# A change to a kernel

A Trainium2 kernel in Tile for eight cores. Each change is traced through the code before it is run; then its result is given, and at the end why.

## The inputs

From the reference program:

~~~python
D_MODEL = 1024
BATCH = 1
SEQ = 1024
DEPTH = 2
CHUNK = 64
NORM_EPS = 1e-6
A_HEAD_DIM = 64
A_WIDTH = D_MODEL // 2
A_HEADS = A_WIDTH // A_HEAD_DIM
A_DECAY_LORA = 64
A_ICLR_LORA = 64
A_VRES_LORA = 32
A_GATE_LORA = 128
A_GN_EPS = 64e-5
B_HEAD_DIM = 128
B_WIDTH = D_MODEL // 2
B_HEADS = B_WIDTH // B_HEAD_DIM
B_CONV = 4
EVEN_IN = 3 * A_WIDTH + 4 * B_WIDTH + 2 * B_HEADS
MIX_WIDTH = A_WIDTH + B_WIDTH
C_HEAD_DIM = 64
C_HEADS = D_MODEL // C_HEAD_DIM
C_WIDTH = C_HEADS * C_HEAD_DIM
C_WINDOW_CHUNKS = 8
C_MAX_REL = 256
D_FF = 4 * D_MODEL
PLE_DIM = 256
N_EVEN = (DEPTH + 1) // 2
N_ODD = DEPTH // 2
kernel_name = 'hybrid_rwkv7_gdn_chunkattn_trunk'
~~~

The reference program's inputs, by name, type and shape, before any split over the cores:

~~~text
x: bfloat16 [1, 1024, 1024]
p: bfloat16 [2, 1, 1024, 256]
norm_mix_g: bfloat16 [2, 1024]
norm_ffn_g: bfloat16 [2, 1024]
even_w_in: bfloat16 [1, 1024, 3592]
rwkv_mu_proj: bfloat16 [1, 3, 512]
rwkv_mu_lora: bfloat16 [1, 3, 1024]
rwkv_w0: bfloat16 [1, 512]
rwkv_w1: bfloat16 [1, 1024, 64]
rwkv_w2: bfloat16 [1, 64, 512]
rwkv_a0: bfloat16 [1, 512]
rwkv_a1: bfloat16 [1, 1024, 64]
rwkv_a2: bfloat16 [1, 64, 512]
rwkv_g1: bfloat16 [1, 1024, 128]
rwkv_g2: bfloat16 [1, 128, 512]
rwkv_k_k: bfloat16 [1, 512]
rwkv_k_a: bfloat16 [1, 512]
rwkv_r_k: bfloat16 [1, 8, 64]
rwkv_ln_g: bfloat16 [1, 512]
rwkv_ln_b: bfloat16 [1, 512]
rwkv_v_mu: bfloat16 [0, 1024]
rwkv_v0: bfloat16 [0, 512]
rwkv_v1: bfloat16 [0, 1024, 32]
rwkv_v2: bfloat16 [0, 32, 512]
gdn_conv_w: bfloat16 [1, 4, 1536]
gdn_a_log: bfloat16 [1, 4]
gdn_dt_bias: bfloat16 [1, 4]
gdn_norm_g: bfloat16 [1, 128]
even_w_out: bfloat16 [1, 1024, 1024]
attn_w_qkv: bfloat16 [1, 1024, 3072]
attn_q_g: bfloat16 [1, 64]
attn_k_g: bfloat16 [1, 64]
attn_rel_bias: bfloat16 [1, 16, 513]
attn_w_out: bfloat16 [1, 1024, 1024]
mlp_w1: bfloat16 [2, 1024, 4096]
mlp_w2: bfloat16 [2, 4096, 1024]
ple_w_proj: bfloat16 [2, 256, 1024]
ple_norm_g: bfloat16 [2, 1024]
ple_w_gate: bfloat16 [2, 1024, 1024]
~~~

## The kernel

This version passes the check below. Parts that the changes do not touch are left out, as marked.

~~~python
import math
import numpy as np
import concourse.bass as bass
from concourse import mybir
AF = mybir.ActivationFunctionType
ALU = mybir.AluOpType
AX = mybir.AxisListType
BF = mybir.dt.bfloat16
FH = mybir.dt.float16
F32 = mybir.dt.float32
FR = mybir.dt.float32r
ALL = [list(range(8))]
# ... lines 13 to 29 left out
    same = (t[:, None] // 64) == (t[None, :] // 64)
# ... lines 31 to 48 left out
class Emit:
    def __init__(self, tc, ins, outs):
        self.tc, self.nc, self.ins, self.outs = tc, tc.nc, ins, outs
# ... lines 52 to 60 left out
    def pst(self, shape=(128, 512), dt=F32):
        if self.psx is not None:
            self.flip ^= 1
            if self.flip:
                return self.psx.tile(list(shape), dt, name="ps", tag="psx")
        return self.psp.tile(list(shape), dt, name="ps", tag="ps")
    def piece(self, key, pool, gate=None):
        nc, ins = self.nc, self.ins
        nm, i, q = key
        t = pool.tile([128, 8, 1024], BF, name="wst", tag="wst")
        if gate is not None:
            nc.gpsimd.tensor_copy(t[0:1, 0, 0:1], gate)
        if nm == "wo0":
            for h in range(2):
                nc.sync.dma_start(out=t[h * 64:h * 64 + 64], in_=ins["even_w_out"][0, h * 512:h * 512 + 512, :].rearrange("(r p) n -> p r n", p=64))
            return t
        if nm == "w1":
            src = ins["mlp_w1"][i].rearrange("(k p) n -> p k n", p=128)[:, :, q * 1024:(q + 1) * 1024]
        elif nm == "w2":
            src = ins["mlp_w2"][i, q * 1024:(q + 1) * 1024, :].rearrange("(k p) n -> p k n", p=128)
        elif nm == "wg":
            src = ins["ple_w_gate"][i].rearrange("(k p) n -> p k n", p=128)
        else:
            src = ins["attn_w_out"][0].rearrange("(k p) n -> p k n", p=128)
        nc.sync.dma_start(out=t[:], in_=src)
        return t
# ... lines 87 to 97 left out
        ps = self.pst((128, 1024), FH)
# ... lines 99 to 103 left out
    def setup(self):
        nc, ins, cp = self.nc, self.ins, self.cp
# ... lines 106 to 109 left out
        ch = cp.tile([128, h.shape[1]], FH, name="ch")
# ... lines 111 to 116 left out
        self.id16 = ch[:, 0:128]
# ... lines 118 to 120 left out
        self.blk16 = ch[:, o:o + 128]
# ... lines 122 to 135 left out
    def bcast_row(self, pool, src, n, nm, eng=None):
# ... lines 137 to 139 left out
    def load_a(self, pa):
        nc, ins, pid = self.nc, self.ins, self.pid
        B, C1 = self.B, self.C1
# ... lines 143 to 146 left out
        wA = self.wA = pa.tile([128, 8, 322], BF, name="wA")
# ... lines 148 to 150 left out
        ld = nc.sync.dma_start
# ... lines 152 to 188 left out
        ld(out=wa2[0:64, 0:64], in_=ins["rwkv_w2"][0])
        ld(out=wa2[64:128, 64:128], in_=ins["rwkv_a2"][0])
        g2 = self.g2 = B.tile([128, 64], BF, name="g2")
        ld(out=g2[:], in_=ins["rwkv_g2"][0])
        wa0 = self.wa0 = B.tile([1, 4, 128], BF, name="wa0")
        for i, nm in enumerate(("rwkv_w0", "rwkv_a0")):
            ld(out=wa0[:, :, i * 64:i * 64 + 64], in_=ins[nm][0:1, :].unsqueeze(1).to_broadcast([1, 4, 64]))
        self.kaB = self.bcast_row(B, ins["rwkv_k_a"][0:1, :], 64, "kaB", nc.sync)
        self.rkB = self.bcast_row(B, ins["rwkv_r_k"][0], 64, "rkB", nc.sync)
        self.lngB = self.bcast_row(B, ins["rwkv_ln_g"][0:1, :], 64, "lngB", nc.sync)
# ... lines 199 to 204 stand in the diff
        for k in range(8):
            if eng == "v":
# ... lines 207 to 213 stand in the diff
        z = [pa.tile([128, 1027], FH, name=f"z{i}") for i in range(3)]
        z3 = pa.tile([128, 1025], FH, name="z3")
# ... lines 216 to 221 left out
        Bb = self.Bb = K.tile([128, 8, 2, 64], FH, name="Bb")
        Kb = self.Kb = K.tile([128, 8, 2, 64], FH, name="Kb")
        self.Kd = K.tile([128, 8, 2, 128], FH, name="Kd")
# ... lines 225 to 235 left out
        def scale(c):
# ... lines 237 to 297 left out
        def mix(j, h):
            zt, d = ((z3, self.rk), (z4, self.vg))[j]
            ps = self.pst()
            for i in range(4):
                t0 = (h * 4 + i) * 128
# ... lines 303 to 308 stand in the diff
                for k in range(8):
                    nc.tensor.matmul(pl[:, i * 128:(i + 1) * 128], w[:, k, i * 128:(i + 1) * 128], ho[:, k, o:o + 128], start=(o == 2 and k == 0), stop=(o == 1 and k == 7))
# ... lines 311 to 313 left out
        A.activation(tg[:], pl[:, 128:256], AF.Tanh, scale=0.5)
        V.tensor_copy(hm[64:128, 0:128], pl[64:128, 0:128])
        V.tensor_scalar(hm[:, 128:256], tg[:], 0.5, 0.5, op0=ALU.mult, op1=ALU.add)
        hid = self.hid = B.tile([128, 8, 256], FH, name="hid")
        with tc.collective(replica_groups=ALL, shared_outs=[hid[:]], sems=1) as cc:
            (recv,) = cc.sems
            inc = cc.remote_dma_broadcast_einops(hid[:], hm[:], remote_sem=recv, repeat="R p f -> S p R f")
# ... lines 321 to 345 left out
        def sumsq(i, hf):
            sq = pa.tile([128, 512], BF, name="gsq", tag="gsq", bufs=2)
            V.tensor_tensor(sq[:], s[i][:, hf * 512:hf * 512 + 512], s[i][:, hf * 512:hf * 512 + 512], op=ALU.mult)
            def mm():
                ps = self.pst()
                nc.tensor.matmul(ps[:], self.ones_bf[:], sq[:], start=True, stop=True)
                ln = self.lns[1 - i]
                A.activation(ln[:, hf, :], ps[:], AF.Ln, scale=0.25, bias=self.bias[:, 0:1])
            return mm
        r, k, v = self.rk[:, :, 0:64], self.rk[:, :, 64:128], self.vg[:, :, 0:64]
        self.V = v
# ... lines 357 to 385 stand in the diff
        ev[1]()
        conv(1, 1)
# ... lines 388 to 395 left out
                nc.tensor.matmul(psw[h][:, i * 128:(i + 1) * 128], hid[:, h * 4 + i, 0:128], self.wa2[:], start=False, stop=(i == 3), skip_group_check=True)
        psg = self.pst()
# ... lines 398 to 407 stand in the diff
        ev[0]()
        sgf = sg[:].rearrange("p c j -> p (c j)")
        pe = []
        for lhs in self.cr:
# ... lines 412 to 422 stand in the diff
        ps = self.pst()
        for c in range(8):
            nc.tensor.matmul(ps[:, c * 2:c * 2 + 2], z[2][0:66, 3 + c * 128:131 + c * 128], self.id16[0:66, 64:66], start=True, stop=True)
        psd = self.pst()
        for c in range(8):
            nc.tensor.matmul(psd[0:64, c * 2:c * 2 + 2], sg[:, c, :], self.co2r[:], start=True, stop=True)
# ... lines 429 to 432 left out
        V.tensor_scalar(y[:], ba[:, :, 1], al32[:, 1:2], None, op0=ALU.add)
        ny = C.tile([128, 8], F32, name="gny")
        V.scalar_tensor_tensor(ny[:], y[:], -1.0, y[:], op0=ALU.mult, op1=ALU.min)
        A.activation(eG[:], v3(pe[0][:]), AF.Exp)
        be = self.be = K.tile([128, 8], F32, name="be")
        A.activation(be[:], ba[:, :, 0], AF.Tanh, scale=0.5)
        A.activation(ny[:], ny[:], AF.Exp)
        ea = C.tile([128, 1], F32, name="gea")
        A.activation(ea[:], al32[:, 0:1], AF.Exp)
# ... lines 442 to 459 stand in the diff
        R16 = self.R16 = K.tile([64, 8, 128], FH, name="R16")
        A4 = K.tile([128, 8, 4, 128], FH, name="A4")
        self.ATr, self.Arb, Aak, self.Ark = [A4[:, :, i, :] for i in range(4)]
        BTs, pps = {}, {}
        def inner_t(c):
# ... lines 465 to 471 stand in the diff
                A.activation(BTs[c][:], ps[0:64, :], AF.Copy)
        def inner_m(c):
            BT = BTs[c]
            G.tensor_copy(R16[:, c, :], BT[:, 384:512].bitcast(F32))
            pm = self.pst()
            nc.tensor.matmul(pm[:, 0:256], BT[:, 0:128], BT[:, 256:512], start=True, stop=True)
            nc.tensor.matmul(pm[:, 256:512], BT[:, 128:256], BT[:, 256:512], start=True, stop=True)
# ... lines 479 to 492 left out
        nbe = self.nbe = K.tile([128, 8], F32, name="nbe")
# ... lines 494 to 509 left out
        def norm(i, hf):
            sl = slice(hf * 512, hf * 512 + 512)
# ... lines 512 to 521 left out
        E = self.gE = K.tile([128, 32], F32, name="gE")
# ... lines 523 to 548 left out
        for e in range(2):
            rr = slice(e * 64, e * 64 + 64)
            G.tensor_tensor(Kb[rr, :, e, :], k2[rr], eS[rr], op=ALU.mult)
        self.XR = XR = K.tile([128, 8, 128], FH, name="XR")
        G.tensor_copy(XR[:, :, 0:64], At[:].bitcast(F32))
        self.diagD = K.tile([64, 16, 64], F32, name="diagD")
        G.tensor_tensor(self.diagD[:], self.id16[0:64, 0:64].unsqueeze(1).to_broadcast([64, 16, 64]), D[:].unsqueeze(2).to_broadcast([64, 16, 64]), op=ALU.mult)
        bon = self.bon = B.tile([128, 8, 64], FH, name="bon")
        G.tensor_tensor(bon[:], r, k2[:], op=ALU.mult)
        ps = self.pst()
# ... lines 559 to 565 stand in the diff
        zs = []
        for i in range(5):
            zt = C.tile([128, 8, 128], FH, name="Z" + nm, tag="Z" + nm, bufs=2)
            zs.append(zt)
        nc.vector.tensor_tensor(TT[:], AT[:], self.m1.unsqueeze(1).to_broadcast([128, 8, 128]), op=ALU.mult)
        nc.vector.tensor_tensor(TT[:], TT[:], self.id16.unsqueeze(1).to_broadcast([128, 8, 128]), op=ALU.add)
        ps = self.pst((128, 1024), FH)
        for c in range(8):
            nc.tensor.transpose(ps[:, c * 128:(c + 1) * 128], TT[:, c, :], self.id16)
        nc.scalar.activation(T[:].rearrange("p c t -> p (c t)"), ps[:], AF.Copy)
        yield None
        for i, b in enumerate((2, 4, 8, 16, 32)):
            nb = 128 // (2 * b)
            Z = zs[i]
            v4 = lambda t, h: t[:].rearrange("p c (n two b) -> p c n two b", two=2, b=b)[:, :, :, h, :]
# ... lines 581 to 584 left out
            pv = lambda p: p[:].rearrange("p (c n b) -> p c n b", c=8, b=b)
            nc.vector.tensor_tensor(v4(Z, 0), pv(ps), self.zm[i].rearrange("p (n b) -> p n b", b=b).unsqueeze(1).to_broadcast([128, 8, nb, b]), op=ALU.mult)
            yield None
            if b < 32:
                pb = self.pst()
                for c in range(8):
                    sl = slice(c * 64, (c + 1) * 64)
                    nc.tensor.matmul(pb[:, sl], TT[:, c, :], v4(Z, 0)[:, c], start=True, stop=False)
                    nc.tensor.matmul(pb[:, sl], self.id16, v4(T, 0)[:, c], start=False, stop=True)
                nc.scalar.activation(v4(T, 0), pv(pb), AF.Copy)
# ... lines 595 to 602 stand in the diff
        nc = self.nc
        self.WU = WU = C.tile([128, 8, 128], FH, name="WU")
        for h in range(2):
            ps = self.pst()
# ... lines 607 to 613 stand in the diff
            ps = self.pst()
            for i in range(4):
                c = h * 4 + i
                nc.tensor.matmul(ps[0:64, i * 128:(i + 1) * 128], WU[:, c, 0:64], self.Bb[:, c].rearrange("p e j -> p (e j)"), start=True, stop=True)
            nc.vector.tensor_tensor(MT[:, h * 8:h * 8 + 8, :], self.diagD[:, h * 8:h * 8 + 8, :], ps[0:64, :].rearrange("p (c j) -> p c j", c=8), op=ALU.add)
            ps = self.pst()
            for i in range(4):
# ... lines 621 to 626 stand in the diff
        self.junk = C.tile([128, 64], BF, name="junkc")
        self.Ysum = C.tile([128, 8], F32, name="Ysum")
        self.Ysq = C.tile([128, 8], F32, name="Ysq")
        yield
    def rwkv_step(self, ch):
        nc = self.nc
        c, e = divmod(ch, 2)
# ... lines 634 to 646 stand in the diff
        if e == 1:
            nc.scalar.activation(self.Y[:, c, :], self.py[:], AF.Copy, accum_out=self.Ysum[:, c:c + 1])
            nc.scalar.activation(self.junk[:], self.py[:], AF.Square, accum_out=self.Ysq[:, c:c + 1])
    def post_prep(self, C):
        nc = self.nc
        B = self.B
        bc = lambda t: t[:].unsqueeze(1).to_broadcast([128, 8, 64])
        bon = self.bon
        nc.gpsimd.tensor_tensor(bon[:], bon[:], bc(self.rkB), op=ALU.mult)
        yield
        bs = B.tile([128, 8], F32, name="bs")
        nc.vector.tensor_reduce(bs[:], bon[:], axis=AX.X, op=ALU.add)
        self.G1 = G1 = B.tile([128, 8, 64], FH, name="G1")
        nc.gpsimd.tensor_tensor(G1[:], self.gg[:], bc(self.lngB), op=ALU.mult)
        yield
        self.BV = bv = B.tile([128, 8, 64], F32, name="bv")
        nc.gpsimd.tensor_tensor(bv[:], self.V, bs[:].unsqueeze(2).to_broadcast([128, 8, 64]), op=ALU.mult)
        self.SG = sg = B.tile([128, 8, 64], F32, name="sgate")
        nc.vector.scalar_tensor_tensor(sg[:], self.tgate[:], 1.0, self.gate, op0=ALU.add, op1=ALU.mult)
        ng = B.tile([128, 64], F32, name="ngh")
        nc.vector.tensor_scalar(ng[:], self.ngB[:], 0.5, None, op0=ALU.mult)
        yield
        nc.gpsimd.tensor_tensor(bv[:], bv[:], bc(self.lnbB), op=ALU.add)
        yield
        nc.gpsimd.tensor_tensor(bv[:], bv[:], self.gg[:], op=ALU.mult)
        yield
        nc.gpsimd.tensor_tensor(sg[:], sg[:], bc(ng), op=ALU.mult)
        yield
    def rwkv_out(self, C, h, dst):
        nc = self.nc
        cs = slice(h * 4, h * 4 + 4)
        sm, sq = self.Ysum[:, cs], self.Ysq[:, cs]
# ... lines 679 to 682 left out
        nc.vector.scalar_tensor_tensor(vr[:], sq, 1.0 / 64, vr[:], op0=ALU.mult, op1=ALU.subtract)
# ... lines 684 to 693 stand in the diff
        yield
    def gdn_pre(self, K, C):
        nc = self.nc
        qT, kT = self.qT, self.kT
        self.ATg = ATg = K.tile([128, 8, 128], FH, name="ATg")
        self.qkT = qkT = K.tile([128, 8, 128], FH, name="qkT")
        pk = [self.pst(), self.pst()]
        for c in range(8):
            t = slice(c * 128, (c + 1) * 128)
            nc.tensor.matmul(pk[c // 4][:, (c % 4) * 128:(c % 4) * 128 + 128], kT[:, t], kT[:, t], start=True, stop=True)
        for c in range(8):
            nc.vector.scalar_tensor_tensor(ATg[:, c, :], pk[c // 4][:, (c % 4) * 128:(c % 4) * 128 + 128], self.nbe[:, c:c + 1], self.Ds[:, c, :], op0=ALU.mult, op1=ALU.mult)
        yield
    def gdn_rows(self, K, C):
        nc = self.nc
        qT, kT, E, Kd, Dm, qkT = self.qT, self.kT, self.gE, self.Kd, self.Dm, self.qkT
        p3 = lambda p, n: p[:, 0:8 * n].rearrange("p (c j) -> p c j", c=8)
        b3 = lambda a, n: a.unsqueeze(2).to_broadcast([128, 8, n])
        self.XG = XG = K.tile([128, 8, 192], FH, name="XG")
        Kr = C.tile([128, 8, 128], FH, name="Kr")
        pk = self.pst((128, 1024), FH)
        for c in range(8):
            t = slice(c * 128, (c + 1) * 128)
# ... lines 717 to 723 stand in the diff
        yield
        pv = self.pst((128, 1024), FH)
        for c in range(8):
            nc.tensor.transpose(pv[:, c * 64:(c + 1) * 64], self.s2[:, c * 128:(c + 1) * 128], self.id16[0:64, 0:64])
        nc.scalar.activation(XG[:, :, 0:64], p3(pv, 64), AF.Copy, scale=0.5)
        yield
        pq = self.pst((128, 1024), FH)
        self.Qd = Qd = K.tile([128, 8, 128], FH, name="Qd")
# ... lines 732 to 734 left out
        for c in range(8):
            nc.scalar.activation(Qd[:, c, :], pq[:, c * 128:(c + 1) * 128], AF.Copy, scale=E[:, c:c + 1])
        yield
        nc.vector.tensor_tensor(Dm[:], Dm[:], self.le16.unsqueeze(1).to_broadcast([128, 8, 128]), op=ALU.mult)
        for h in range(2):
            p = self.pst()
            for i in range(4):
                t = slice((h * 4 + i) * 128, (h * 4 + i + 1) * 128)
# ... lines 743 to 748 stand in the diff
        for h in range(4):
            ps = self.pst()
# ... lines 751 to 793 stand in the diff
            nc.vector.tensor_tensor(self.dst_g[:, c, :], self.po[:], self.SG[:, c, :], op=ALU.mult)
            nc.scalar.activation(self.junk[:], self.po[:], AF.Square, accum_out=self.ossq[:, c:c + 1])
    def ffn(self, P, F, xr, gB, w1, w2, nm):
        nc = self.nc
        hn = P.tile([128, 1024], FH, name="hn", tag="hn")
        self.rms_rows(P, xr, gB, hn[:], "f" + nm)
# ... lines 800 to 814 left out
        pa, pb = self.pst(), self.pst()
# ... lines 816 to 821 left out
    def ple_load(self, i):
        nc, ins = self.nc, self.ins
        P = self.pp
        pt = P.tile([128, 256], BF, name="pt", tag="pt")
        nc.sync.dma_start(out=pt[:], in_=ins["p"][i, 0])
        wp = P.tile([128, 2, 1024], BF, name="wp", tag="wp")
        nc.sync.dma_start(out=wp[:], in_=ins["ple_w_proj"][i].rearrange("(k p) n -> p k n", p=128))
        pg = P.tile([128, 1024], BF, name="pg", tag="pg")
        nc.sync.dma_start(out=pg[:], in_=ins["ple_norm_g"][i:i + 1, :].to_broadcast([128, 1024]))
        return pt, wp, pg
    def ple_pre(self, i, ld):
        nc = self.nc
# ... lines 834 to 840 stand in the diff
        pT = P.tile([128, 256], FH, name="pT", tag="pT")
        nc.vector.tensor_copy(pT[:], ps[:, 0:256])
        pn = self.lp.tile([128, 1024], FH, name=f"pn{i}")
        ssq = P.tile([128, 2], F32, name="pssq", tag="pssq")
        p2 = [self.pst(), self.pst()]
        for n in range(2):
            for k in range(2):
                nc.tensor.matmul(p2[n][:], pT[:, k * 128:(k + 1) * 128], wp[:, k, n * 512:(n + 1) * 512], start=(k == 0), stop=(k == 1))
            junk = P.tile([128, 512], BF, name="junkp", tag="junkp")
            nc.scalar.activation(junk[:], p2[n][:], AF.Square, accum_out=ssq[:, n:n + 1])
        rs = P.tile([128, 1], F32, name="prs", tag="prs")
        nc.vector.tensor_tensor(rs[:], ssq[:, 0:1], ssq[:, 1:2], op=ALU.add)
        nc.vector.tensor_scalar(rs[:], rs[:], 4.0 / 1024, 4e-6, op0=ALU.mult, op1=ALU.add)
        nc.gpsimd.tensor_tensor(rs[:], rs[:], self.mhalf[:, 0:1], op=ALU.pow)
        for n in range(2):
            sl = slice(n * 512, (n + 1) * 512)
            nc.vector.scalar_tensor_tensor(pn[:, sl], p2[n][:], rs[:, 0:1], pg[:, sl], op0=ALU.mult, op1=ALU.mult)
        return pn
    def ple(self, P, xr, wg, pn):
# ... lines 860 to 864 left out
        for n in range(2):
# ... lines 866 to 869 left out
            sl = slice(n * 512, (n + 1) * 512)
# ... lines 871 to 873 left out
    def outproj(self, xr, yT, wo):
        nc = self.nc
        for n in range(2):
# ... lines 877 to 879 left out
            sl = slice(n * 512, (n + 1) * 512)
            nc.vector.tensor_tensor(xr[:, sl], xr[:, sl], ps[:], op=ALU.add)
    def attn_load(self):
        nc, ins, pid, cp, P = self.nc, self.ins, self.pid, self.lp, self.pp
        self.wa = cp.tile([128, 8, 384], BF, name="wa16")
        wsrc = ins["attn_w_qkv"][0].rearrange("(k p) n -> p k n", p=128)
        for i in range(3):
# ... lines 887 to 923 stand in the diff
        for i in range(2):
            o = P.tile([128, 1024], FH, name=f"aqk{i}")
            for hf in range(2):
# ... lines 927 to 929 left out
                sq = P.tile([128, 512], BF, name="asq", tag="asq", bufs=2)
                nc.scalar.activation(sq[:], ps[:], AF.Square)
# ... lines 932 to 943 left out
        V = P.tile([128, 8, 128], FH, name="aV")
# ... lines 945 to 950 left out
        for b in range(8):
# ... lines 952 to 954 left out
            for h in range(2):
# ... lines 956 to 967 left out
                pt = self.pst((128, 1024), FH)
# ... lines 969 to 972 left out
                po = self.pst()
# ... lines 974 to 976 left out
    def run(self):
        tc, nc, ins = self.tc, self.nc, self.ins
        from contextlib import ExitStack
        self.psx, self.flip = None, 0
        with ExitStack() as st:
            self.cp = cp = st.enter_context(tc.sbuf_pool(name="cp", bufs=1))
            self.psp = st.enter_context(tc.psum_pool(name="psp", bufs=4))
            if DEBUG:
                self.dbgp = st.enter_context(tc.sbuf_pool(name="dbgp", bufs=1))
            self.idbf = cp.tile([128, 128], BF, name="idbf")
            self.blkbf = cp.tile([128, 128], BF, name="blkbf")
            self.setup()
            with ExitStack() as sL, ExitStack() as sx:
# ... lines 990 to 1036 stand in the diff
                cc.wait_inc(recv, inc, acquire=[a2r[:]])
            with tc.sbuf_pool(name="wst2", bufs=4, reuse_waits="tile") as wB, tc.sbuf_pool(name="P", bufs=1, reuse_waits="tile") as P, tc.psum_pool(name="psa", bufs=2, reuse_waits="tile") as self.psa:
                g = a2r[0:1, 0, 0:1]
                w1_0 += [self.piece(("w1", 0, q), wB, g) for q in (2, 3)]
                w2_0 = [self.piece(("w2", 0, q), wB, g) for q in range(2)]
                s4 = P.tile([128, 4], F32, name="s4")
                s8 = P.tile([128, 8], F32, name="s8")
                nc.vector.tensor_tensor(s8[:].unsqueeze(2), a2r[:, :, 128:129], a2r[:, :, 128:129], op=ALU.mult)
                ss = s8[:].rearrange("p (h two) -> p h two", two=2)
                nc.vector.scalar_tensor_tensor(s4[:], ss[:, :, 0], 1e-6, ss[:, :, 1], op0=ALU.add, op1=ALU.add)
                nc.gpsimd.tensor_tensor(s4[:], s4[:], self.mhalf[:, 0:4], op=ALU.pow)
                yv = a2r[:, :, 64:128].rearrange("p (h two) d -> p h two d", two=2)
# ... lines 1049 to 1065 stand in the diff
                with tc.sbuf_pool(name="At", bufs=1, reuse_waits="tile") as A:
                    hn = P.tile([128, 1024], FH, name="hn", tag="hn")
                    ssq = P.tile([128, 1], F32, name="ssql1")
                    junk = P.tile([128, 1024], BF, name="junk", tag="junk")
                    nc.scalar.activation(junk[:], xr[:], AF.Square, accum_out=ssq[:])
                    nc.vector.tensor_scalar(ssq[:], ssq[:], 1.0 / 1024, 1e-6, op0=ALU.mult, op1=ALU.add)
                    nc.gpsimd.tensor_tensor(ssq[:], ssq[:], self.mhalf[:, 0:1], op=ALU.pow)
                    nc.vector.tensor_scalar(hn[:], xr[:], ssq[:, 0:1], None, op0=ALU.mult)
# ... lines 1074 to 1076 left out
                    with tc.collective(replica_groups=ALL, shared_outs=[hall[:]], sems=1) as cc:
                        (recv,) = cc.sems
                        inc = cc.remote_dma_broadcast_einops(hall[:].rearrange("p r k t -> p r (k t)"), hmine[:].rearrange("p k t -> p (k t)"), remote_sem=recv, repeat="R p f -> S p R f")
# ... lines 1080 to 1088 left out
                    with tc.collective(replica_groups=ALL, shared_outs=[orc[:]], sems=1) as cc:
                        (recv,) = cc.sems
                        inc = cc.remote_dma_broadcast_einops(orc[:], oat[:], remote_sem=recv, rearrange="R p S f -> S p R f")
# ... lines 1092 to 1097 left out
                with tc.sbuf_pool(name="F1", bufs=1, reuse_waits="tile") as F:
# ... lines 1099 to 1103 left out
                    with tc.collective(replica_groups=ALL, shared_outs=[xall[:]], sems=1) as cc:
                        (recv,) = cc.sems
                        inc = cc.remote_dma_broadcast_einops(xall[:], xo[:], remote_sem=recv, repeat="R p f -> S p R f")
# ... lines 1107 to 1110 left out
        ps = self.pst((128, 1024), FH)
# ... lines 1112 to 1116 left out
    def rwkv_steps(self, C, dst):
        out = iter(())
        for ch in range(16):
            self.rwkv_step(ch)
            yield
            next(out, None)
            if ch % 8 == 7:
                out = self.rwkv_out(C, ch // 8, dst)
                next(out)
        yield from out
    def gdn_steps(self):
        for ch in range(16):
            self.gdn_step(ch)
            yield
    @staticmethod
    def chain_of(first, *rest):
        yield from first
        for r in rest:
            yield from r()
    @staticmethod
    def drain(gens):
        last = [None] * len(gens)
        live = list(range(len(gens)))
        while live:
            for i in list(live):
                try:
                    last[i] = next(gens[i])
                except StopIteration:
                    live.remove(i)
        return last
def kernel(tc, ins, outs):
    Emit(tc, ins, outs).run()
~~~

## The check

Each version is built for the chip and then run in the instruction-level simulator with its race detector on. The run must end, and the outputs must be finite and agree with the reference within bounds. A version can fail by a data race, a semaphore race, a deadlock, NaN or inf, wrong values, a read of memory that it has not written, or a refusal by the build. The simulator fills memory that was never written with NaN and refuses most reads of bytes that still belong to an earlier tile. Tile gives a tile its slot at its first write; tiles of one tag take their slots in the order in which the code first writes them, while other ready work may be reordered; a deadlock over slots is found when the kernel is built. The race detector takes semaphore waits and drains, with what follows from them, as order. Queue order serves between TensorE's matmuls and transposes, except in the row-tile case below; on another engine it does not order a compute instruction's write after an earlier compute instruction's read, whatever the distance. It also counts as data races, when nothing orders them, two engines on one PSUM bank and 32-partition quadrant, reads included; two matmuls from different row tiles of one tiling mode into one bank and quadrant; and two Pool instructions in which different Q7 cores both read or both write the same 16 partitions, the cores being counted from each operand's start partition. A wait on an engine's compute instruction covers its earlier compute instructions. Most reads of SBUF or PSUM bytes last written under another tensor's name are refused, padding included.

## Change 1, to the kernel above

~~~diff
--- before.py
+++ after.py
@@ -199,6 +199,22 @@
         self.lnbB = self.bcast_row(B, ins["rwkv_ln_b"][0:1, :], 64, "lnbB", nc.sync)
         self.ngB = B.tile([128, 64], BF, name="ngB")
         ld(out=self.ngB[:], in_=ins["gdn_norm_g"][0:1, bass.ds((pid % 2) * 64, 64)].to_broadcast([128, 64]))
+    def rel_bias(self, P):
+        nc = self.nc
+        self.bm = [self.cp.tile([128, 640], BF, name=f"bm{h}") for h in range(2)]
+        for h in range(2):
+            rb = P.tile([1, 513], BF, name=f"rb{h}")
+            nc.sync.dma_start(out=rb[:], in_=self.ins["attn_rel_bias"][0, h:h + 1, :])
+            rv = P.tile([1, 768], BF, name=f"rv{h}")
+            nc.gpsimd.tensor_copy(rv[:, 0:383], rb[:, 512:513].to_broadcast([1, 383]))
+            nc.gpsimd.tensor_copy(rv[:, 383:768], rb[:, 128:513][:, ::-1])
+            sd = nc.dram_tensor(f"rvd{h}", [1, 768], BF)
+            nc.sync.dma_start(out=sd[:, :], in_=rv[:])
+            sk = nc.dram_tensor(f"rvs{h}", [128, 768], BF)
+            nc.sync.dma_start(out=sk[:, :], in_=sd[0:1, :].to_broadcast([128, 768]))
+            base = sk[:, :]
+            skew = bass.AP(base.tensor, 127, [[767, 128], [1, 640]])
+            nc.sync.dma_start(out=self.bm[h][:], in_=skew)
     def fold(self, w, a, b, eng="v"):
         nc = self.nc
         w16 = w[:].bitcast(FH)
@@ -207,7 +223,7 @@
                 nc.vector.tensor_scalar(w16[:, k, a:b], w[:, k, a:b], self.g0[:, k:k + 1], None, op0=ALU.mult)
             else:
                 nc.scalar.activation(w16[:, k, a:b], w[:, k, a:b], AF.Copy, scale=self.g32[:, k:k + 1])
-    def front(self, pa, K, C):
+    def front(self, pa, K, C, R):
         nc, tc, pid = self.nc, self.tc, self.pid
         B = self.B
         V, A, G = nc.vector, nc.scalar, nc.gpsimd
@@ -303,6 +319,7 @@
                 nc.tensor.matmul(ps[:, i * 128:(i + 1) * 128], zt[:, t0 + 1:t0 + 129], dm[:, 2 + j, :], start=True, stop=False)
                 nc.tensor.matmul(ps[:, i * 128:(i + 1) * 128], zt[:, t0:t0 + 128], dm[:, j, :], start=False, stop=True)
             V.tensor_copy(d[:, h * 4:h * 4 + 4, :].rearrange("p c t -> p (c t)"), ps[:])
+        self.rel_bias(pa)
         pl = self.pst()
         for i in range(2):
             for w, o in ((la, 2), (lb, 1)):
@@ -357,29 +374,29 @@
         self.gate = self.vg[:, :, 64:128]
         bc = lambda t: t[:].unsqueeze(1).to_broadcast([128, 8, 64])
         tt = lambda o, a, b, op: V.tensor_tensor(o, a, b, op=op)
-        t1 = C.tile([128, 8, 64], FH, name="t1")
+        t1 = R.tile([128, 8, 64], FH, name="t1")
         tt(t1[:], k, bc(self.kkB), ALU.mult)
-        sq = C.tile([128, 8, 64], F32, name="sq", tag="f2", bufs=2)
+        sq = R.tile([128, 8, 64], F32, name="sq", tag="f2", bufs=2)
         self.fold(self.wA, 0, 128, "a")
         A.activation(sq[:], t1[:], AF.Square)
         ev[0]()
-        rn = C.tile([128, 8], F32, name="rn")
+        rn = R.tile([128, 8], F32, name="rn")
         V.tensor_reduce(rn[:], sq[:], axis=AX.X, op=ALU.add)
         V.tensor_scalar(rn[:], rn[:], 1e-6, None, op0=ALU.add)
         G.tensor_tensor(rn[:], rn[:], self.mhalf[:, 0:8], op=ALU.pow)
         ev[1]()
         ev = [proj(w16, 0, 128, hf, z[0], 3) for hf in range(2)]
         self.fold(self.wA, 256, 322, "a")
-        kah = C.tile([128, 64], F32, name="kah")
+        kah = R.tile([128, 64], F32, name="kah")
         V.tensor_scalar(kah[:], self.kaB[:], 0.5, None, op0=ALU.mult)
-        kam = C.tile([128, 64], F32, name="kam")
+        kam = R.tile([128, 64], F32, name="kam")
         V.tensor_scalar(kam[:], self.kaB[:], -0.5, 1.0, op0=ALU.mult, op1=ALU.add)
         V.tensor_copy(self.le32r[:], self.le32)
         V.tensor_copy(self.id32r[:], self.id16)
         for d, m in zip(self.cr, (self.cle, self.clt, self.cgt)):
             V.tensor_copy(d[:], m)
         V.tensor_copy(self.co2r[:], self.co2)
-        kk = C.tile([128, 8, 64], FH, name="kk")
+        kk = R.tile([128, 8, 64], FH, name="kk")
         tt(kk[:], t1[:], rn[:].unsqueeze(2).to_broadcast([128, 8, 64]), ALU.mult)
         ev[0]()
         conv(1, 0)
@@ -398,10 +415,10 @@
         for c in range(8):
             nc.tensor.matmul(psg[:, c * 64:(c + 1) * 64], hid[:, c, 128:256], self.g2[:], start=True, stop=True)
         v3 = lambda ap: ap.rearrange("p (c j) -> p c j", c=8)
-        sgw = C.tile([128, 8, 128], F32, name="sgw")
+        sgw = R.tile([128, 8, 128], F32, name="sgw")
         for h in range(2):
             A.activation(sgw[:, h * 4:h * 4 + 4, :].rearrange("p c j -> p (c j)"), psw[h][:], AF.Tanh, scale=0.5)
-        sg = C.tile([128, 8, 64], FR, name="sg")
+        sg = R.tile([128, 8, 64], FR, name="sg")
         V.tensor_scalar(sg[:], sgw[:, :, 0:64], 0.5, 0.5, op0=ALU.mult, op1=ALU.add)
         tha = sgw[:, :, 64:128]
         ev = [proj(w16, 256, 66, 1, z[2], 3)]
@@ -412,11 +429,11 @@
             ps = self.pst()
             nc.tensor.matmul(ps[:], lhs[:], sgf, start=True, stop=True)
             pe.append(ps)
-        aa = C.tile([128, 8, 64], FH, name="aa")
+        aa = R.tile([128, 8, 64], FH, name="aa")
         V.tensor_scalar(aa[:], tha, 0.5, 0.5, op0=ALU.mult, op1=ALU.add)
-        bb = self.bb = C.tile([128, 8, 64], FH, name="bb")
+        bb = self.bb = R.tile([128, 8, 64], FH, name="bb")
         tt(bb[:], kk[:], aa[:], ALU.mult)
-        eG, eGn, eX, eS = [C.tile([128, 8, 64], F32, name=f"e{n}") for n in "GNXS"]
+        eG, eGn, eX, eS = [R.tile([128, 8, 64], F32, name=f"e{n}") for n in "GNXS"]
         A.activation(eX[:], v3(pe[1][:]), AF.Exp)
         A.activation(eGn[:], v3(pe[0][:]), AF.Exp, scale=-1.0)
         ba = B.tile([128, 8, 2], F32, name="ba")
@@ -442,18 +459,18 @@
         A.activation(eS[:], v3(pe[2][:]), AF.Exp)
         D = self.D = K.tile([64, 16], F32, name="D")
         A.activation(D[:], psd[0:64, 0:16], AF.Exp)
-        At = C.tile([128, 8, 64], FR, name="At")
+        At = R.tile([128, 8, 64], FR, name="At")
         V.scalar_tensor_tensor(At[:], kk[:], -1.0, eX[:], op0=ALU.mult, op1=ALU.mult)
-        Bt = C.tile([128, 8, 64], FR, name="Bt")
+        Bt = R.tile([128, 8, 64], FR, name="Bt")
         tt(Bt[:], bb[:], eGn[:], ALU.mult)
-        t2 = C.tile([128, 8, 64], F32, name="t2", tag="f2", bufs=2)
+        t2 = R.tile([128, 8, 64], F32, name="t2", tag="f2", bufs=2)
         tt(t2[:], tha, bc(kah), ALU.mult)
         tt(t2[:], t2[:], bc(kam), ALU.add)
-        k2 = self.k2 = C.tile([128, 8, 64], FH, name="k2")
+        k2 = self.k2 = R.tile([128, 8, 64], FH, name="k2")
         tt(k2[:], t2[:], k, ALU.mult)
-        Kt = C.tile([128, 8, 64], FR, name="Kt")
+        Kt = R.tile([128, 8, 64], FR, name="Kt")
         tt(Kt[:], k2[:], eGn[:], ALU.mult)
-        Rt = C.tile([128, 8, 64], FR, name="Rt")
+        Rt = R.tile([128, 8, 64], FR, name="Rt")
         tt(Rt[:], r, eG[:], ALU.mult)
         self.tgate = B.tile([128, 8, 64], FH, name="tgate")
         A.activation(self.tgate[:], self.gate, AF.Tanh, scale=0.5)
@@ -465,7 +482,7 @@
             pps[c] = ps = self.pst()
             for i, sx in enumerate((Bt, Kt, At, Rt)):
                 nc.tensor.matmul(ps[0:64, i * 128:(i + 1) * 128], sx[:, c, :], self.id32r[:], start=True, stop=True)
-            BTs[c] = C.tile([64, 512], FR, name="BT", tag="BT", bufs=4)
+            BTs[c] = R.tile([64, 512], FR, name="BT", tag="BT", bufs=4)
             if c % 2 and c > 2:
                 V.tensor_copy(BTs[c][:], ps[0:64, :])
             else:
@@ -559,7 +576,7 @@
         for c in range(8):
             nc.tensor.matmul(ps[:, c * 64:(c + 1) * 64], Aak[:, c], v[:, c, :], start=True, stop=True)
         A.activation(XR[:, :, 64:128], ps[:].rearrange("p (c j) -> p c j", c=8), AF.Copy)
-    def invert(self, C, AT, nm):
+    def invert(self, C, AT, nm, act):
         nc = self.nc
         TT = C.tile([128, 8, 128], FH, name="TT" + nm)
         T = C.tile([128, 8, 128], FH, name="T" + nm)
@@ -595,8 +612,14 @@
                 yield None
             pa = self.pst()
             for c in range(8):
-                nc.tensor.matmul(pa[:, c * 64:(c + 1) * 64], Z[:, c, :], v4(TT, 1)[:, c], start=True, stop=True)
-            nc.vector.tensor_tensor(v4(TT, 1), v4(TT, 1), pv(pa), op=ALU.add)
+                sl = slice(c * 64, (c + 1) * 64)
+                nc.tensor.matmul(pa[:, sl], Z[:, c, :], v4(TT, 1)[:, c], start=True, stop=not act)
+                if act:
+                    nc.tensor.matmul(pa[:, sl], self.id16, v4(TT, 1)[:, c], start=False, stop=True)
+            if act:
+                nc.scalar.activation(v4(TT, 1), pv(pa), AF.Copy)
+            else:
+                nc.vector.tensor_tensor(v4(TT, 1), v4(TT, 1), pv(pa), op=ALU.add)
             yield None
         yield TT
     def rwkv_mid(self, C, TT):
@@ -607,7 +630,7 @@
             for c in range(4):
                 nc.tensor.matmul(ps[:, c * 128:(c + 1) * 128], TT[:, h * 4 + c, :], self.XR[:, h * 4 + c, :], start=True, stop=True)
             nc.scalar.activation(WU[:, h * 4:h * 4 + 4, :].rearrange("p c t -> p (c t)"), ps[:], AF.Copy)
-        yield
+            yield
         self.MT = MT = C.tile([64, 16, 64], FH, name="MTr")
         self.QT = QT = C.tile([64, 8, 128], FH, name="QTr")
         for h in range(2):
@@ -621,6 +644,8 @@
                 c = h * 4 + i
                 nc.tensor.matmul(ps[0:64, i * 128:(i + 1) * 128], WU[:, c, 0:64], self.Arb[:, c, :], start=True, stop=True)
             nc.vector.tensor_tensor(QT[:, h * 4:h * 4 + 4, :], self.R16[:, h * 4:h * 4 + 4, :], ps[0:64, :].rearrange("p (c j) -> p c j", c=4), op=ALU.add)
+            if h == 0:
+                yield
         self.H = C.tile([64, 17, 64], FH, name="H")
         nc.vector.memset(self.H[:, 0, :], 0.0)
         self.Y = C.tile([128, 8, 64], F32, name="Y")
@@ -634,13 +659,13 @@
         r = slice(e * 64, e * 64 + 64)
         H = self.H
         if ch < 15:
-            ps = self.psc.tile([64, 64], F32, name="chr", tag="chr")
-            nc.tensor.matmul(ps[:], self.Bb[:, c, e, :], self.WU[:, c, 64:128], start=True, stop=False)
-            nc.tensor.matmul(ps[:], self.Kb[:, c, e, :], self.V[:, c, :], start=False, stop=False)
-            nc.tensor.matmul(ps[:], self.MT[:, ch, :], H[:, ch, :], start=False, stop=True)
-            nc.vector.tensor_copy(H[:, ch + 1, :], ps[:])
+            ps = self.pst()[0:64, 0:64]
+            nc.tensor.matmul(ps, self.Bb[:, c, e, :], self.WU[:, c, 64:128], start=True, stop=False)
+            nc.tensor.matmul(ps, self.Kb[:, c, e, :], self.V[:, c, :], start=False, stop=False)
+            nc.tensor.matmul(ps, self.MT[:, ch, :], H[:, ch, :], start=False, stop=True)
+            nc.vector.tensor_copy(H[:, ch + 1, :], ps)
         if e == 0:
-            self.py = self.psc.tile([128, 64], F32, name="py", tag="py")
+            self.py = self.psc.tile([128, 64], F32, name="py", tag="py", bufs=2)
             nc.tensor.matmul(self.py[:], self.Arb[:, c, :], self.WU[:, c, 64:128], start=True, stop=False, skip_group_check=True)
             nc.tensor.matmul(self.py[:], self.Ark[:, c, :], self.V[:, c, :], start=False, stop=False, skip_group_check=True)
         nc.tensor.matmul(self.py[r, :], self.QT[:, c, r], H[:, ch, :], start=False, stop=(e == 1), skip_group_check=True)
@@ -684,10 +709,13 @@
         nc.vector.tensor_scalar(vr[:], vr[:], 0.0, 64e-5, op0=ALU.max, op1=ALU.add)
         nc.gpsimd.tensor_tensor(vr[:], vr[:], self.mhalf[:, 0:4], op=ALU.pow)
         yield
+        yield
         nc.vector.tensor_tensor(mn[:], mn[:], vr[:], op=ALU.mult)
         for i in range(4):
             c = h * 4 + i
             nc.vector.tensor_scalar(self.Y[:, c, :], self.Y[:, c, :], vr[:, i:i + 1], mn[:, i:i + 1], op0=ALU.mult, op1=ALU.add)
+            if i % 2:
+                yield
         nc.vector.tensor_tensor(self.Y[:, cs, :], self.Y[:, cs, :], self.G1[:, cs, :], op=ALU.mult)
         yield
         nc.vector.tensor_tensor(dst[:, cs, :], self.Y[:, cs, :], self.BV[:, cs, :], op=ALU.add)
@@ -717,7 +745,9 @@
             nc.tensor.transpose(pk[:, t], kT[:, t], self.id16)
         nc.scalar.activation(Kr[:].rearrange("p c t -> p (c t)"), pk[:], AF.Copy)
         yield
-        nc.vector.tensor_tensor(XG[:, :, 64:192], p3(pk, 128), b3(E[:, 0:8], 128), op=ALU.mult)
+        nE = C.tile([128, 8], F32, name="nE")
+        nc.vector.tensor_scalar(nE[:], E[:, 0:8], -1.0, None, op0=ALU.mult)
+        nc.vector.tensor_tensor(XG[:, :, 64:192], p3(pk, 128), b3(nE[:], 128), op=ALU.mult)
         for e in range(2):
             rr = slice(e * 64, e * 64 + 64)
             nc.gpsimd.tensor_tensor(Kd[rr, :, e, :], Kr[rr], b3(E[:, 8:16], 128)[rr], op=ALU.mult)
@@ -743,6 +773,10 @@
                 nc.tensor.matmul(p[:, i * 128:(i + 1) * 128], kT[:, t], qT[:, t], start=True, stop=True)
             nc.vector.tensor_tensor(qkT[:, h * 4:h * 4 + 4, :].rearrange("p c t -> p (c t)"), p[:], Dm[:, h * 4:h * 4 + 4, :].rearrange("p c t -> p (c t)"), op=ALU.mult)
             yield
+        self.dG = dG = K.tile([128, 16, 128], FH, name="dG")
+        for e in range(2):
+            nc.gpsimd.tensor_tensor(dG[:].rearrange("p (c e) t -> p c e t", e=2)[:, :, e, :], self.id16.unsqueeze(1).to_broadcast([128, 8, 128]), b3(E[:, 16 + e * 8:24 + e * 8], 128), op=ALU.mult)
+            yield
     def gdn_mid(self, C, TT):
         nc = self.nc
         self.UW = UW = C.tile([128, 8, 192], FH, name="UW")
@@ -751,43 +785,50 @@
             for i in range(2):
                 c = h * 2 + i
                 nc.tensor.matmul(ps[:, i * 192:(i + 1) * 192], TT[:, c, :], self.XG[:, c, :], start=True, stop=True)
-            for i in range(2):
-                c = h * 2 + i
-                nc.scalar.activation(UW[:, c, 0:64], ps[:, i * 192:i * 192 + 64], AF.Copy, scale=self.be[:, c:c + 1])
-                nc.scalar.activation(UW[:, c, 64:192], ps[:, i * 192 + 64:(i + 1) * 192], AF.Copy, scale=self.nbe[:, c:c + 1])
-        yield
+            if h % 2:
+                for i in range(2):
+                    c = h * 2 + i
+                    nc.scalar.activation(UW[:, c, :], ps[:, i * 192:(i + 1) * 192], AF.Copy, scale=self.be[:, c:c + 1])
+                yield
+            else:
+                nc.vector.tensor_tensor(UW[:, h * 2:h * 2 + 2, :], ps[:, 0:384].rearrange("p (c j) -> p c j", c=2), self.be[:, h * 2:h * 2 + 2].unsqueeze(2).to_broadcast([128, 2, 192]), op=ALU.mult)
         self.MTg = MT = C.tile([128, 16, 128], FH, name="MTg")
         self.QTg = QT = C.tile([128, 8, 128], FH, name="QTg")
+        self.S = C.tile([128, 17, 64], FH, name="S")
+        nc.gpsimd.memset(self.S[:, 0, :], 0.0)
         for h in range(4):
             ps = self.pst()
-            for i in range(2):
-                c = h * 2 + i
-                nc.tensor.matmul(ps[:, i * 256:(i + 1) * 256], UW[:, c, 64:192], self.Kd[:, c].rearrange("p e j -> p (e j)"), start=True, stop=True)
             for i in range(4):
                 c, e = divmod(h * 4 + i, 2)
-                nc.vector.scalar_tensor_tensor(MT[:, h * 4 + i, :], self.id16, self.gE[:, 16 + e * 8 + c:17 + e * 8 + c], ps[:, i * 128:(i + 1) * 128], op0=ALU.mult, op1=ALU.add)
-        for h in range(2):
-            ps = self.pst()
-            for i in range(4):
-                c = h * 4 + i
-                nc.tensor.matmul(ps[:, i * 128:(i + 1) * 128], self.Qd[:, c, :], self.id16, start=True, stop=False)
-                nc.tensor.matmul(ps[:, i * 128:(i + 1) * 128], UW[:, c, 64:192], self.qkT[:, c, :], start=False, stop=True)
-            nc.scalar.activation(QT[:, h * 4:h * 4 + 4, :].rearrange("p c t -> p (c t)"), ps[:], AF.Copy)
-        self.S = C.tile([128, 17, 64], FH, name="S")
-        nc.vector.memset(self.S[:, 0, :], 0.0)
-        yield
+                nc.tensor.matmul(ps[:, i * 128:(i + 1) * 128], UW[:, c, 64:192], self.Kd[:, c, e, :], start=True, stop=False)
+                nc.tensor.matmul(ps[:, i * 128:(i + 1) * 128], self.id16, self.dG[:, h * 4 + i, :], start=False, stop=True)
+            o = MT[:, h * 4:h * 4 + 4, :].rearrange("p c t -> p (c t)")
+            if h % 2:
+                nc.vector.tensor_copy(o, ps[:])
+                yield
+            else:
+                nc.scalar.activation(o, ps[:], AF.Copy)
+            if h % 2 == 0:
+                q = h // 2
+                ps = self.pst()
+                for i in range(4):
+                    c = q * 4 + i
+                    nc.tensor.matmul(ps[:, i * 128:(i + 1) * 128], self.Qd[:, c, :], self.id16, start=True, stop=False)
+                    nc.tensor.matmul(ps[:, i * 128:(i + 1) * 128], UW[:, c, 64:192], self.qkT[:, c, :], start=False, stop=True)
+                nc.scalar.activation(QT[:, q * 4:q * 4 + 4, :].rearrange("p c t -> p (c t)"), ps[:], AF.Copy)
+                yield
     def gdn_step(self, ch):
         nc = self.nc
         c, e = divmod(ch, 2)
         r = slice(e * 64, e * 64 + 64)
         S, UW = self.S, self.UW
         if ch < 15:
-            ps = self.psc.tile([128, 64], F32, name="chg", tag="chg")
-            nc.tensor.matmul(ps[:], self.Kd[:, c, e, :], UW[:, c, 0:64], start=True, stop=False)
-            nc.tensor.matmul(ps[:], self.MTg[:, ch, :], S[:, ch, :], start=False, stop=True)
-            nc.vector.tensor_copy(S[:, ch + 1, :], ps[:])
+            ps = self.pst()[:, 0:64]
+            nc.tensor.matmul(ps, self.Kd[:, c, e, :], UW[:, c, 0:64], start=True, stop=False)
+            nc.tensor.matmul(ps, self.MTg[:, ch, :], S[:, ch, :], start=False, stop=True)
+            nc.vector.tensor_copy(S[:, ch + 1, :], ps)
         if e == 0:
-            self.po = self.psc.tile([128, 64], F32, name="po", tag="po")
+            self.po = self.psc.tile([128, 64], F32, name="po", tag="po", bufs=2)
             nc.tensor.matmul(self.po[:], self.qkT[:, c, :], UW[:, c, 0:64], start=True, stop=False, skip_group_check=True)
         nc.tensor.matmul(self.po[r, :], self.QTg[:, c, r], S[:, ch, :], start=False, stop=(e == 1), skip_group_check=True)
         if e == 1:
@@ -834,7 +875,7 @@
         P = self.pp
         pt, wp, pg = ld
         ph = P.tile([128, 256], FH, name="ph", tag="ph")
-        nc.gpsimd.tensor_copy(ph[:], pt[:])
+        nc.vector.tensor_copy(ph[:], pt[:])
         ps = self.pst((128, 1024), FH)
         for k in range(2):
             nc.tensor.transpose(ps[:, k * 128:(k + 1) * 128], ph[:, k * 128:(k + 1) * 128], self.id16)
@@ -887,37 +928,18 @@
             nc.sync.dma_start(out=self.wa[:, :, i * 128:(i + 1) * 128], in_=wsrc[:, :, bass.ds(i * 1024 + pid * 128, 128)])
         self.g1 = P.tile([128, 8], BF, name="g1a")
         self.qgb = P.tile([128, 2], BF, name="qgb")
-        self.rb = [P.tile([1, 513], BF, name=f"rb{h}") for h in range(2)]
         with nc.allow_non_contiguous_dma("small"):
-            nc.gpsimd.dma_start(out=self.g1[:], in_=ins["norm_mix_g"][1:2, :].rearrange("o (k p) -> p (o k)", p=128))
+            nc.sync.dma_start(out=self.g1[:], in_=ins["norm_mix_g"][1:2, :].rearrange("o (k p) -> p (o k)", p=128))
             for i, nm in enumerate(("attn_q_g", "attn_k_g")):
                 for h in range(2):
-                    nc.gpsimd.dma_start(out=self.qgb[h * 64:(h + 1) * 64, i:i + 1], in_=ins[nm][0:1, :].rearrange("o d -> d o"))
-        for h in range(2):
-            nc.gpsimd.dma_start(out=self.rb[h][:], in_=ins["attn_rel_bias"][0, h:h + 1, :])
+                    nc.sync.dma_start(out=self.qgb[h * 64:(h + 1) * 64, i:i + 1], in_=ins[nm][0:1, :].rearrange("o d -> d o"))
     def attn_weights(self):
         nc, cp, P = self.nc, self.lp, self.pp
         self.wa16 = self.wa[:].bitcast(FH)
         for k in range(8):
             nc.vector.tensor_scalar(self.wa16[:, k, :], self.wa[:, k, :], self.g1[:, k:k + 1], None, op0=ALU.mult)
         self.qkg = cp.tile([128, 2], F32, name="qkg")
-        nc.gpsimd.tensor_copy(self.qkg[:], self.qgb[:])
-        self.bm = [cp.tile([128, 640], BF, name=f"bm{h}") for h in range(2)]
-        for h in range(2):
-            rb = self.rb[h]
-            rv = P.tile([1, 768], BF, name=f"rv{h}")
-            nc.vector.tensor_copy(rv[:, 0:383], rb[:, 512:513].to_broadcast([1, 383]))
-            nc.vector.tensor_copy(rv[:, 383:768], rb[:, 128:513][:, ::-1])
-            sd = nc.dram_tensor(f"rvd{h}", [1, 768], BF)
-            nc.gpsimd.dma_start(out=sd[:, :], in_=rv[:])
-            sk = nc.dram_tensor(f"rvs{h}", [128, 768], BF)
-            nc.gpsimd.dma_start(out=sk[:, :], in_=sd[0:1, :].to_broadcast([128, 768]))
-            base = sk[:, :]
-            skew = bass.AP(base.tensor, 127, [[767, 128], [1, 640]])
-            bm = self.bm[h]
-            nc.gpsimd.dma_start(out=bm[:], in_=skew)
-            nc.vector.memset(bm[0:64, 576:640], -1e30)
-            nc.vector.memset(bm[64:128, 0:64], -1e30)
+        nc.vector.tensor_copy(self.qkg[:], self.qgb[:])
     def attention(self, P, hall, dst):
         nc = self.nc
         qk = []
@@ -990,47 +1012,64 @@
                 self.psx = sx.enter_context(tc.psum_pool(name="psx", bufs=4))
                 self.B = B = sL.enter_context(tc.sbuf_pool(name="B", bufs=1))
                 K = sL.enter_context(tc.sbuf_pool(name="K", bufs=1))
-                sC1 = ExitStack()
-                self.C1 = C1 = sC1.enter_context(tc.sbuf_pool(name="C1", bufs=1))
-                with tc.sbuf_pool(name="pa", bufs=1, side="right") as pa, tc.manual_schedule():
-                    self.front(pa, K, C1)
+                self.C1 = C1 = sL.enter_context(tc.sbuf_pool(name="C1", bufs=1))
+                with tc.sbuf_pool(name="R", bufs=1) as R, tc.sbuf_pool(name="pa", bufs=1, side="right") as pa, tc.manual_schedule():
+                    self.front(pa, K, C1, R)
                 self.lp = lp = st.enter_context(tc.sbuf_pool(name="lp", bufs=1, side="right", reuse_waits="tile"))
                 a2a = lp.tile([128, 8, 132], FH, name="a2a")
                 a2r = lp.tile([128, 8, 132], FH, name="a2r")
                 xr = lp.tile([128, 1024], F32, name="xr")
                 wA = st.enter_context(tc.sbuf_pool(name="wst", bufs=3, side="right", reuse_waits="tile"))
+                wo0 = self.piece(("wo0", 0, 0), wA)
+                w1_0 = [self.piece(("w1", 0, q), wA) for q in range(2)]
                 sI = ExitStack()
                 I = sI.enter_context(tc.sbuf_pool(name="I", bufs=1, side="right", reuse_waits="tile"))
                 sx.close()
                 self.psx = None
                 self.psc = sL.enter_context(tc.psum_pool(name="psc", bufs=1, reuse_waits="tile"))
+                C = sL.enter_context(tc.sbuf_pool(name="C", bufs=1, reuse_waits="tile"))
                 with tc.manual_schedule(engines=ENGS):
                     nc.gpsimd.memset(a2a[:, :, 129:132], 0.0)
-                    inv_r = self.invert(I, self.ATr, "r")
-                    next(inv_r)
-                    for _ in self.gdn_pre(K, C1):
-                        pass
-                    inv_g = self.invert(I, self.ATg, "g")
-                    TTr, TTg, _, _ = self.drain([inv_r, inv_g, self.gdn_rows(K, C1), self.post_prep(C1)])
-                    sC1.close()
-                    C = sL.enter_context(tc.sbuf_pool(name="C", bufs=1, reuse_waits="tile"))
+                    for h in range(2):
+                        nc.gpsimd.memset(self.bm[h][0:64, 576:640], -1e30)
+                        nc.gpsimd.memset(self.bm[h][64:128, 0:64], -1e30)
+                    res = {}
                     ssq = self.ossq = C.tile([128, 8], F32, name="ossq")
                     self.dst_g = a2a[:, :, 64:128]
-                    rw = self.chain_of(self.rwkv_mid(C, TTr), lambda: self.rwkv_steps(C, a2a[:, :, 0:64]))
-                    gd = self.chain_of(self.gdn_mid(C, TTg), lambda: self.gdn_steps())
-                    self.drain([rw, gd])
+                    def rw():
+                        for t in self.invert(I, self.ATr, "r", True):
+                            yield
+                        yield from self.rwkv_mid(C, t)
+                        yield from self.rwkv_steps(C, a2a[:, :, 0:64])
+                    def gd():
+                        yield
+                        yield from self.gdn_pre(K, C1)
+                        for t in self.invert(I, self.ATg, "g", False):
+                            yield
+                        yield from self.gdn_mid(C, t)
+                        yield from self.gdn_steps()
+                    def other():
+                        for _ in range(3):
+                            yield
+                        yield from self.gdn_rows(K, C1)
+                        yield from self.post_prep(C1)
+                    self.drain([rw(), gd(), other()])
                     nc.vector.tensor_scalar(ssq[:], ssq[:], 1.0 / 128, None, op0=ALU.mult)
                     nc.gpsimd.tensor_tensor(a2a[:, :, 128:129], ssq[:].unsqueeze(2), self.phalf[:].unsqueeze(2), op=ALU.pow)
-                tc.no_sync_barrier()
                 sP = ExitStack()
                 self.pp = sP.enter_context(tc.sbuf_pool(name="pp", bufs=1, side="right", reuse_waits="tile"))
-                xb = self.pp.tile([128, 1024], BF, name="xb", tag="pg")
+                xb = self.pp.tile([128, 1024], BF, name="xb")
                 nc.sync.dma_start(out=xb[:], in_=ins["x"][0, bass.ds(self.pid * 128, 128), :])
                 ld = self.ple_load(0)
                 self.attn_load()
-                wo0 = self.piece(("wo0", 0, 0), wA)
-                w1_0 = [self.piece(("w1", 0, q), wA) for q in range(2)]
                 gf = [self.bcast_row(lp, ins["norm_ffn_g"][i:i + 1, :], 1024, f"gf{i}", nc.sync) for i in range(2)]
+                tc.no_sync_barrier()
+                nc.vector.tensor_copy(self.idbf[:], self.id16)
+                nc.vector.tensor_copy(self.blkbf[:], self.blk16)
+                nc.vector.tensor_copy(xr[:], xb[:])
+                pn = [self.ple_pre(0, ld), None]
+                pn[1] = self.ple_pre(1, self.ple_load(1))
+                self.attn_weights()
             with tc.collective(replica_groups=ALL, shared_outs=[a2r[:]], sems=1) as cc:
                 (recv,) = cc.sems
                 inc = cc.remote_dma_broadcast_einops(a2r[:], a2a[:], remote_sem=recv, rearrange="R p S f -> S p R f")
@@ -1049,17 +1088,11 @@
                 nc.vector.tensor_tensor(yv, yv, s4[:].unsqueeze(2).unsqueeze(3).to_broadcast([128, 4, 2, 64]), op=ALU.mult)
                 yT = P.tile([128, 8, 128], FH, name="yT", tag="yT")
                 self.tr_blocks(a2r, yT)
-                nc.gpsimd.tensor_copy(xr[:], xb[:])
                 self.outproj(xr, yT, wo0)
                 w2_0 += [self.piece(("w2", 0, q), wA, g) for q in (2, 3)]
                 wg0 = self.piece(("wg", 0, 0), wA, g)
                 with tc.sbuf_pool(name="F0", bufs=1) as F:
                     self.ffn(P, F, xr[:], gf[0][:], w1_0, w2_0, "0")
-                nc.vector.tensor_copy(self.idbf[:], self.id16)
-                nc.vector.tensor_copy(self.blkbf[:], self.blk16)
-                pn = [self.ple_pre(0, ld), None]
-                pn[1] = self.ple_pre(1, self.ple_load(1))
-                self.attn_weights()
                 sP.close()
                 sI.close()
                 self.ple(P, xr, wg0, pn[0])
~~~

### Trace

1. The hunks, in order.
   - `rel_bias`: new; `bm` moves to pool `cp`, `rb`/`rv` to `pa`, DRAM `rvd`/`rvs`, DMAs on sync, copies on Pool. It is called in `front` after `mix`.
   - `front`: temporaries go from `C1` to the new pool `R`.
   - `invert`: gets `act`, with an identity matmul and ACT copy instead of the DVE add.
   - `rwkv_mid`, `rwkv_out`: more yields.
   - `rwkv_step`, `gdn_step`: tags `chr`/`chg` give way to `pst()`; `py`/`po` get `bufs=2`.
   - `gdn_rows`: `nE`, a negated `XG`, new `dG`.
   - `gdn_mid`: `be` for all 192 columns, `dG` added through PE, yields.
   - `ple_pre`, `attn_load`, `attn_weights`: engines and queues change.
   - `run`: pools, three generators, loads and `ple_pre` moved earlier, barrier moved.

2. `rel_bias` indices. `rv[:, 0:383]` and `rv[:, 383:768]` cover 383 + 385 = 768. `rb[:, 128:513][:, ::-1]` has 385 elements. Skew AP: offset 127, rows step 767; row 127 starts at 127 + 127·767 = 97536 and ends at 98175, while `sk` has 128·768 = 98304. In bounds. Every source element is written by the broadcast DMA.

3. Do the DMAs `rv` → `sd` → `sk` → `bm` see stale DRAM? The Trainium skill's DMA page says that one queue does not order a read after an earlier write; a completion wait is needed. Those accesses name tensors `sd` and `sk`, and the hand-built AP carries `base.tensor`, so the dependency tracker has the tensor to find the writer by. It generates the semaphores, and the move from the Pool queue to sync keeps the same edges. Pool's `tensor_copy` of SBUF data is a listed operation and involves no PSUM. The `bm` memsets follow on Pool with disjoint halves, columns 576:640 and 0:64, after the DMA through the same tile.

4. Could a reader keep a tile of `R` after the pool closes? `At`, `Rt`, `Bt`, `Kt`, `BT` are read in `front`; `XR`, `R16`, `diagD`, `bon`, `be`, `nbe`, `gE` are in `K` or `B`. `self.bb` and `self.k2` have no printed reader outside. `post_prep` uses `bon`, `gg`, `tgate`, `V`. Closed on the printed lines.

5. Banks. `psp` has 4. `psx` closes before `psc` opens, and `psc` holds `py`×2 and `po`×2 = 4. The total is 8; each `pst` tile is 2 KiB, one bank, also as (128,1024) fp16.

6. Is a `pst` slot held over a yield by one generator while another needs it? `invert` consumes `ps`, `pb`, `pa` before each yield. `gdn_pre` takes two and reads both in the same piece. `gdn_mid` even h takes one, copies it, then one more for QT and copies it. Each step copies its tile at once. Every release comes earlier in code order than the write that needs the slot, so no cycle.

7. Order of the generators, as Python attributes and as writes. `invert` yields 1, then 3 for each of b = 2, 4, 8, 16, then 2, then `TT`: 16, if omitted lines 581–584 have no yield. rw: inversion in rounds 1–16, `rwkv_mid` 17–20, ch 0 in round 21. gd: yield in 1, `gdn_pre` 2, inversion 3–18, `gdn_mid` UW 19–20, MT/QT 21–24, ch 0 in 25. other: `gdn_rows` from round 4: `Kr` 4, `XG`/`Kd` 5, `XG[:, :, 0:64]` 6, `Qd` 7, `qkT` 8–9, `dG` 10–11; `post_prep` 12–17.
   First uses: `XG` 19, `dG`, `Qd`, `qkT`, `Kd` 21, `SG` 26 — all later than their writers. `junk` and `Ysum` are made in round 20; first used at 22. Extra yields in 581–584 would only delay the readers.

8. `rwkv_out(0)` starts in round 29, before ch 8. Its yields: two after pow, two in the loop, one after G1, one at the end, so 6, finished by round 35; `rwkv_out(1)` starts after ch 15 in round 37. `G1` and `BV` exist. `yield from out` empties the second.

9. Does the sign survive? Formerly W = nbe·TT·(E·K); now be·TT·(−E·K). These agree if `nbe` = −`be`; the definition of `nbe` follows line 493 and is left out. The name and the use in `ATg` fit, and V's columns already used `be`. `UW[:, h*2:h*2+2, :]` takes [128,2,192] from `ps[:, 0:384]` with matching shape and one PSUM input.

10. `dG` index: `"p (c e) t"` puts c·2+e at E column 16+e·8+c. Old MT: `16 + e * 8 + c` with c, e = divmod(h·4+i, 2). Trip h=0,i=0: column 16; h=1,i=3: index 7, c=3, e=1, column 27; last, index 15: column 31. Equal. fp16 diagonal rounding ends in an fp16 MT anyway.

11. PSUM flags. The new pairs are start, then accumulate on the same columns, before the next slice's start. The PSUM page says that `first_mm` clears the bank's bits, not data; earlier slices are finished, so nothing is lost. For `invert`, `id16` adds `v4(TT, 1)` and ACT writes the same view; the matmul reads come earlier and the write depends on `pa`. `py[r, :]` keeps its form with its own bank.

12. Pool cores. `Kd[rr]` at start 64 uses cores 0–3 on partitions 64–127, with `E[:, 8:16]`; `dG` reads `E[:, 16:32]` with cores 4–7. Could that be the counted read pair? The columns differ, so the bytes do not overlap, but the pair is counted by the 16 partitions, not by the bytes, so it needs a wait or an explicit drain. `dG` itself always starts at 0, and its `e` halves interleave in disjoint rows. Likely closed, if Tile orders the pair with a wait.

13. `run` tail. `xb` now has its own slot, so `ple_load(1)` waits only for `pt`, `wp`, `pg` of `ple_pre(0)`, which is traced before it. `xr` is written by DVE before `outproj` adds. `idbf` and `blkbf` are copied earlier than any printed use. `wo0` and two `w1` fill the 3 slots of `wst`, as before, and later pieces wait for their readers.

14. Space. `front` gains roughly 5 KiB of `rb`/`rv`, 2.5 KiB of `bm` and 4 KiB of `dG`; `pp` loses the first and gains 2 KiB, `lp` loses `bm`. Later the remainder of `C1` stays beside `C`. The total cannot be formed from printed lines.

15. Weighing: nothing certain fails. The riskiest new access is the read of `dG` in `gdn_mid`, closed by the round count (11 against 21); the unseen SBUF total and the unseen `nbe` remain. The forecast is a pass, with a build refusal over space as the next possibility.

Verdict before the run: it passes the check (chance of passing: 73 in 100).

### Result

The version passed the check.

## Why change 1 passed

A near version deadlocked:

~~~text
concourse.bass_interp.DeadlockException: Deadlock detected!
Tile pg_1977 (needed by I-1978, InstDMACopy from kernel.py::871) is waiting for a slot of tag 'pg' (without tag= or offset=, a tile's tag is its name) of pool 'pp' (bufs=1); all of that tag's slots are held by xb_1971.
If the tiles on a line above must be live at the same time, raise bufs= for their tag or give some of them another tag.
Core 0, ins I-1994, InstTileBarrier from kernel.py::1066 deadlocked waiting for instruction I-1978, InstDMACopy from kernel.py::871 to start in instruction I-1994
[cut]
~~~

From that version to this one:

~~~diff
--- before.py
+++ after.py
@@ -1059,5 +1059,5 @@
                 sP = ExitStack()
                 self.pp = sP.enter_context(tc.sbuf_pool(name="pp", bufs=1, side="right", reuse_waits="tile"))
-                xb = self.pp.tile([128, 1024], BF, name="xb", tag="pg")
+                xb = self.pp.tile([128, 1024], BF, name="xb")
                 nc.sync.dma_start(out=xb[:], in_=ins["x"][0, bass.ds(self.pid * 128, 128), :])
                 ld = self.ple_load(0)
~~~

The change moves `tc.no_sync_barrier()` from before `xb` to after the loads and before `nc.vector.tensor_copy(xr[:], xb[:])`, the only printed reader of `xb`. `ple_load(0)`, whose `pg` is a tile of tag `pg` in the `bufs=1` pool `pp`, therefore stands on the loads' side of the barrier, and the reader that would free `xb` on the other side.

The near version gave `xb` the tag `pg`. Its message names all three links: `pg_1977` waits for the slot, `xb_1971` holds it, and `InstTileBarrier` I-1994 waits for I-1978, the DMA into `pg`, to start. From the code, the release of `xb` needs the copy behind that barrier, so the wait closes on itself. It is a deadlock found at build, with no program for a chip.

Here `xb = self.pp.tile([128, 1024], BF, name="xb")` takes its own slot, so the `pg` DMA can start and the barrier is met. The second `pg` tile, in `ple_load(1)`, comes after the barrier and after `ple_pre(0, ld)`, which reads the first.

The earlier kernel shared the tag too. There the barrier preceded `xb`, and nothing printed made the copy into `xr` wait for the `pg` DMA. The deciding rule, one live tile per slot across a barrier, comes from the message and the code.

The trace in hindsight. Step 13 came nearest: "`xb` now has its own slot". It tied this to `ple_load(1)`; the message shows the `pg` DMA waiting on `xb` itself, so `ple_load(0)`, and the moved barrier was not tested against the tag. Step 15's riskiest access, `dG`, was not the one. Step 6 left out `pk` of `gdn_rows`, held over one `yield`; rw and gd take one slot each meanwhile, so 3 of 4 are used. Steps 6 and 7 rested on left-out lines in `invert`, step 9 on the unseen definition of `nbe`, step 14 on an unformed total. The pass settles space and the sign of W in the simulator.

To carry over. When a barrier is moved past tile loads, check for each tag with `bufs=1` whether two tiles are first written before the barrier while the first one's last reader stands after it.
